# A change to a kernel

A Trainium2 kernel in raw Bass. Each change is traced through the code before it is run; then its result is given, and at the end why.

## The inputs

From the reference program:

~~~python
D_MODEL = 1024
BATCH = 1
SEQ = 512
DEPTH = 2
D_MIX = 1024
M_HEADS = 4
M_HEAD_DIM = 96
M_WIDTH = M_HEADS * M_HEAD_DIM
M_CHUNK = 128
CONV_WIDTH = 4
A_HEADS = 6
A_NOPE = 64
A_ROPE = 32
A_QK_DIM = A_NOPE + A_ROPE
A_V_DIM = 64
A_WIDTH = A_HEADS * A_V_DIM
A_Q_RANK = 256
A_KV_RANK = 128
ROPE_THETA = 10000.0
Q_BLOCK = 128
C_GROUPS = 4
C_GROUP_DIM = 64
C_WIDTH = C_GROUPS * C_GROUP_DIM
C_CHUNK = 128
IN_SIZES = (M_WIDTH, M_WIDTH, M_WIDTH, M_WIDTH, M_HEADS, M_HEADS,
            A_Q_RANK, A_KV_RANK, A_ROPE, C_WIDTH, C_WIDTH)
D_IN = 4 * M_WIDTH + 2 * M_HEADS + A_Q_RANK + A_KV_RANK + A_ROPE + 2 * C_WIDTH
N_GROUPS = 4
EXPERTS_PER_GROUP = 8
N_EXPERTS = N_GROUPS * EXPERTS_PER_GROUP
TOP_K = 2
D_EXPERT = 256
MOE_BLOCK = 256
EPS = 1e-6
N_MEM = 256
HEAD_DIM = 64
ROT_DIM = HEAD_DIM // 4
ROPE_THETA_2 = 500000.0
NEG_INF = -1e30
N_MIXERS = 3
A_HEADS_2 = D_MODEL // HEAD_DIM
A_WIDTH_2 = A_HEADS_2 * HEAD_DIM
A_PATTERNS = ((128, 1), (512, 4), (2048, 16))
def setup_inputs(seed=0):
    out = dict(first_inputs(seed))
    for name, value in second_inputs(seed + 1).items():
        if name != "x":
            out[name + "_2"] = value
    return out
def setup_inputs(seed=0):
    import zlib
    import numpy as np
    out = dict(_drawn_inputs(seed))
    spreads = {}
    factors = {'m_conv_b': 3.65,
     'a_q_norm': 4.406,
     'a_kv_norm': 2.764,
     'a_q_head_norm': 5.742,
     'a_k_head_norm': 4.276,
     'c_v_norm': 8.0,
     'c_b_s': 2.912,
     'ffn_norm': 3.095,
     'b_group': 8.0,
     'b_expert': 5.574,
     'b_lam_q1_2': 64.0,
     'b_lam_k1_2': 64.0,
     'b_lam_q2_2': 200.0,
     'b_lam_k2_2': 8.0,
     'mem_pre_g_2': 3.049,
     'ffn_post_g_2': 3.163,
     'b_sub_g_2': 19.262}
    for name, (base, spread) in spreads.items():
        noise = np.random.default_rng([zlib.crc32(name.encode()), seed]).standard_normal(out[name].shape)
        drawn = base * np.exp(spread * noise) if base else spread * noise
        out[name] = jnp.asarray(drawn.astype(out[name].dtype))
    for name, factor in factors.items():
        out[name] = (out[name] * factor).astype(out[name].dtype)
    return out
~~~

## The kernel

This version passes the check below. Parts that the changes do not touch are left out, as marked.

~~~python
import concourse.bass as bass
from concourse import mybir
from contextlib import ExitStack
P = 128
D = 1024
S = 512
TT = S // P
KC = D // P
LAYERS = 2
BANK = 512
EPS = 1e-6
M_HEADS, M_DIM = 4, 96
# ... lines 13 to 20 left out
C_GROUPS, C_DIM = 4, 64
# ... lines 22 to 39 left out
HD = 64
# ... lines 41 to 63 left out
def program(nc, a):
    f32, i32 = mybir.dt.float32, mybir.dt.int32
    ACT, ALU, AX = mybir.ActivationFunctionType, mybir.AluOpType, mybir.AxisListType
    ds = bass.ds
    V, A, G, T = nc.vector, nc.scalar, nc.gpsimd, nc.tensor
    ctx = ExitStack()
    with ctx:
        def sb(name, width, dt=f32):
            return ctx.enter_context(nc.sbuf_tensor(name, [P, width], dt))
        def sem(name):
            return ctx.enter_context(nc.semaphore(name))
# ... lines 75 to 81 left out
        tmp = sb("tmp", 11264)
        rope = sb("rope", 2 * TT * (A_ROPE // 2 + ROT // 2))
        stat = sb("stat", 256)
# ... lines 85 to 87 left out
        ps = ctx.enter_context(nc.psum_tensor("ps", [P, 8, BANK], f32))
# ... lines 89 to 99 left out
        def view(buf, at, *shape):
            n = 1
            for s in shape:
                n *= s
            v = buf[:, at:at + n]
            if len(shape) == 1:
                return v
            names = "abcd"[:len(shape)]
            left = " ".join(names)
            return v.rearrange(f"p ({left}) -> p {left}", **{k: s for k, s in zip(names, shape)})
        ident = c_("ident")
        cos1, sin1 = view(rope, 0, TT, 16), view(rope, 64, TT, 16)
        cos2, sin2 = view(rope, 128, TT, 8), view(rope, 160, TT, 8)
        done = {e: sem(f"{e}_phase_done") for e in ("pe", "act", "dve", "pool")}
        const_loaded, par_loaded = sem("const_loaded"), [sem("par0_loaded"), sem("par1_loaded")]
        x_loaded, pos_loaded, mem_loaded = sem("x_loaded"), sem("pos_loaded"), sem("mem_loaded")
        pads_zeroed = sem("pads_zeroed")
        ids_loaded, par2_loaded = sem("ids_loaded"), sem("par2_loaded")
        w_loaded = [sem("w_slot0_loaded"), sem("w_slot1_loaded")]
        w_used = sem("w_used")
        bank_full = sem("bank_full")
        bank_read_dve, bank_read_act = sem("bank_read_dve"), sem("bank_read_act")
        staged, turned, qT_ready, kT_ready = sem("staged"), sem("turned"), sem("qT_ready"), sem("kT_ready")
        scores_ready, max_ready, probs_ready = sem("scores_ready"), sem("max_ready"), sem("probs_ready")
        mixed_ready, probsT_full, probsT_ready = sem("mixed_ready"), sem("probsT_full"), sem("probsT_ready")
        out_full, out_read = sem("out_full"), sem("out_read")
        decay_in, decay_ready = sem("decay_in"), sem("decay_ready")
        normed_out, table_zeroed, table_filled, table_read = (
            sem("normed_out"), sem("table_zeroed"), sem("table_filled"), sem("table_read"))
        e_loaded = [sem(f"e{s}_loaded") for s in range(E_SLOTS)]
        e_rows = [sem(f"e{s}_rows") for s in range(E_SLOTS)]
        e_turned = [sem(f"e{s}_turned") for s in range(E_SLOTS)]
        e_rowsT = [sem(f"e{s}_rowsT") for s in range(E_SLOTS)]
        e_up = [sem(f"e{s}_up") for s in range(E_SLOTS)]
        e_silu = [sem(f"e{s}_silu") for s in range(E_SLOTS)]
        e_hidden = [sem(f"e{s}_hidden") for s in range(E_SLOTS)]
        e_hturned = [sem(f"e{s}_hturned") for s in range(E_SLOTS)]
        e_hiddenT = [sem(f"e{s}_hiddenT") for s in range(E_SLOTS)]
        e_down = [sem(f"e{s}_down") for s in range(E_SLOTS)]
        e_copied = [sem(f"e{s}_copied") for s in range(E_SLOTS)]
        e_stored = [sem(f"e{s}_stored") for s in range(E_SLOTS)]
        pair_loaded = [sem("pair0_loaded"), sem("pair1_loaded")]
        out_stored = sem("out_stored")
        count = {}
        def take(engine, what, n=1):
            at = count.get((engine, what), 0)
            count[(engine, what)] = at + n
            return at
# ... lines 148 to 172 left out
        def copier(name, dst, n, gain=None, parts=P):
            def read(bank):
                src = bank[0:parts, 0:n]
# ... lines 176 to 181 left out
        def turn_jobs(src, chunks, tiles=TT, width=P):
# ... lines 183 to 189 left out
        def turn(name, eng, src, dst, chunks, gain=None, tiles=TT):
# ... lines 191 to 198 left out
        def project(name, eng, lhs, widths, dst, tiles=TT, kc=KC, beside=()):
# ... lines 200 to 225 left out
        def norm(name, eng, src, xn, dst, gain, tiles=TT):
# ... lines 227 to 244 left out
        def attention(name, eng, cfg):
            steps, units = cfg["steps"], cfg["units"]
            n_u = len(units)
            c0, b0 = take(name, "att_step", steps), take(name, "att_unit", steps * n_u)
# ... lines 249 to 260 left out
            qs, ks = room(TT, qd), room(kt, qd)
            qT, kT = room(nq, S), room(nq, kt * P)
            score = [room(S), room(S)]
            prob = [room(S), room(S)]
            probT = [room(TT, P), room(TT, P)]
            nmax, rsum, rinvs = stat[:, 16:18], stat[:, 20:24], stat[:, 24:28]
            scale, mask = cfg["scale"], cfg["mask"]
            k_bank = 7 if nq == 1 else 5
            ahead = nq == 1
            def stage_heads(c):
                if name == "dve":
                    V.tensor_copy(qs, cfg["q"](c))
                    V.tensor_copy(ks, cfg["k"](c)).then_inc(staged, 1)
            def turn_heads(c):
                n = c0 + c + 1
                if name == "dve":
                    eng.wait_ge(turned, n)
                    V.tensor_copy(kT[0:parts], ps[0:parts, k_bank, 0:nq * kt * P]
                                  .rearrange("p (a s) -> p a s", a=nq)).then_inc(kT_ready, 1)
                if name == "pe":
                    eng.wait_ge(staged, n)
                    for j in range(nq):
                        for t in range(TT):
                            T.transpose(ps[0:parts, 6 + j, t * P:(t + 1) * P], qs[:, t, j * parts:(j + 1) * parts], ident)
                    for j in range(nq):
                        for t in range(kt):
                            o = (j * kt + t) * P
                            last = T.transpose(ps[0:parts, k_bank, o:o + P], ks[:, t, j * parts:(j + 1) * parts], ident)
                    last.then_inc(turned, 1)
                if name == "act":
                    eng.wait_ge(turned, n)
                    A.activation(qT[0:parts], ps[0:parts, 6:6 + nq, :], ACT.Copy).then_inc(qT_ready, 1)
            def body(c, more=True):
# ... lines 294 to 300 left out
                def scores(u):
                    lo, hi, t, width = units[u][:4]
                    if u >= 2:
                        eng.wait_ge(max_ready if mask is not None else probs_ready, b + u - 1)
                    for j in range(nq):
                        m = T.matmul(ps[:, u % 2, 0:width], qT[lo:hi, j, t * P:(t + 1) * P], kT[lo:hi, j, 0:width],
                                     start=j == 0, stop=j == nq - 1)
                    m.then_inc(scores_ready, 1)
# ... lines 309 to 316 left out
                def output(u):
                    width, sub = units[u][3], units[u][4]
                    eng.wait_ge(probsT_ready, b + u + 1)
                    if u >= 2:
                        eng.wait_ge(out_read, b + u - 1)
                    ns = width // P
                    for s in range(ns):
                        m = T.matmul(ps[:, 4 + u % 2, 0:cfg["vd"]], probT[u % 2][:, s, :], cfg["v"](c, s, sub),
                                     start=s == 0, stop=s == ns - 1)
                    m.then_inc(out_full, 1)
                def maximum(u):
                    t, width = units[u][2:4]
                    eng.wait_ge(scores_ready, b + u + 1)
                    if u >= 2:
                        eng.wait_ge(probs_ready, b + u - 1)
                    nm = nmax[:, u % 2:u % 2 + 1]
                    if mask is not None:
                        V.scalar_tensor_tensor(out=score[u % 2][:, 0:width], in0=ps[:, u % 2, 0:width], scalar=scale,
                                               in1=mask(t, width), op0=ALU.mult, op1=ALU.add)
                        eng.drain()
                        V.tensor_reduce(nm, score[u % 2][:, 0:width], AX.X, ALU.max, negate=True).then_inc(max_ready, 1)
                    else:
                        V.tensor_reduce(nm, ps[:, u % 2, 0:width], AX.X, ALU.max, negate=True)
                        eng.drain()
                        V.tensor_scalar(nm, nm, scale, None, ALU.mult).then_inc(max_ready, 1)
                def final(u):
                    t, sub = units[u][2], units[u][4]
                    rinv = rinvs[:, u % 4:u % 4 + 1]
                    V.reciprocal(rinv, rsum[:, u % 4:u % 4 + 1])
                    eng.drain()
                    eng.wait_ge(out_full, b + u + 1)
                    V.tensor_scalar(cfg["o"](c, t, sub), ps[:, 4 + u % 2, 0:cfg["vd"]], rinv, None,
                                    ALU.mult).then_inc(out_read, 1)
                def expo(u):
                    width = units[u][3]
                    eng.wait_ge(max_ready, b + u + 1)
                    if u >= 2:
                        eng.wait_ge(probsT_full, b + u - 1)
                    src = ps[:, u % 2, 0:width] if mask is None else score[u % 2][:, 0:width]
                    A.activation(prob[u % 2][:, 0:width], src, ACT.Exp, bias=nmax[:, u % 2:u % 2 + 1],
                                 scale=scale if mask is None else 1.0,
                                 accum_out=rsum[:, u % 4:u % 4 + 1]).then_inc(probs_ready, 1)
                def copyT(u):
                    width = units[u][3]
                    eng.wait_ge(probsT_full, b + u + 1)
                    if u >= 2:
                        eng.wait_ge(out_full, b + u - 1)
                    A.activation(probT[u % 2][:, 0:width // P, :], ps[:, 2 + u % 2, 0:width]
                                 .rearrange("p (a s) -> p a s", s=P), ACT.Copy).then_inc(probsT_ready, 1)
                stages = {"pe": (scores, turn_probs, output), "dve": (maximum, None, final),
# ... lines 367 to 395 left out
        def in_projection(name, eng, l):
            if name == "pool":
                G.memset(qk_pad[:, :, 0:CONV - 1], 0.0).then_inc(pads_zeroed, 1)
# ... lines 399 to 510 left out
        def mlstm(name, eng, l):
            c0 = take(name, "m_step", M_HEADS)
# ... lines 513 to 519 left out
            def body(h):
# ... lines 521 to 531 left out
                if name == "dve":
                    V.tensor_copy(m_q[M], qk_conv[M, ds(h, 1), :].rearrange("p a s -> p (a s)"))
                    V.tensor_copy(m_k[M], qk_conv[M, ds(h + M_HEADS, 1), :].rearrange("p a s -> p (a s)")).then_inc(m_staged, 1)
                if name == "pe":
                    eng.wait_ge(m_staged, n)
                for j in range(TT):
# ... lines 538 to 541 left out
                    if name == "dve":
                        if j >= 2:
                            eng.drain()
                        V.tensor_scalar(m_decay[j % 2][:, 0:width], npeak_bc[:, ds(h, 1), q0:S].rearrange("p a s -> p (a s)"),
                                        u_col[:, j, ds(h, 1)], 0.0, ALU.add, ALU.min).then_inc(m_decay_in, 1)
                        if j >= 1:
                            weigh(j - 1)
                    if name == "act":
                        eng.wait_ge(m_decay_in, b + j + 1)
                        d = m_decay[j % 2][:, 0:width]
                        A.activation(d, d, ACT.Exp).then_inc(m_decayed, 1)
# ... lines 553 to 561 left out
                if name == "dve":
# ... lines 563 to 572 left out
                    V.reciprocal(den, den)
                    eng.drain()
                    for t in range(TT):
                        V.tensor_scalar(mix[:, t, ds(h * M_DIM, M_DIM)], ps[:, 4 + t, 0:M_DIM], den[:, t:t + 1], None, ALU.mult)
                    eng.drain()
            if name in ("pe", "act", "dve"):
                with eng.Fori(0, M_HEADS) as h:
                    body(h)
# ... lines 581 to 594 left out
        def latent_inputs(name, eng, l):
            cq, ckv = proj[:, :, OFF_CQ:OFF_CQ + A_Q_RANK], proj[:, :, OFF_CKV:OFF_CKV + A_KV_RANK]
            junk = view(tmp, 4864, A_Q_RANK)
            if name == "act":
                for t in range(TT):
                    A.activation(junk, cq[:, t, :], ACT.Square, accum_out=stat[:, t:t + 1])
                    eng.drain()
                    A.activation(junk[:, 0:A_KV_RANK], ckv[:, t, :], ACT.Square, accum_out=stat[:, 4 + t:5 + t])
# ... lines 603 to 630 left out
            if name == "pe":
                def job(lhs, w, kc, dst, half, i, t):
                    def run(bank):
                        for k in range(kc):
                            yield T.matmul(bank[:, 0:half], lhs[:, k, t * P:(t + 1) * P], w[:, k, i * half:(i + 1) * half],
# ... lines 636 to 643 left out
            if name == "dve":
# ... lines 645 to 650 left out
                for i, src in enumerate((q_lat, k_lat)):
                    V.tensor_tensor(lat_w, src, src, ALU.mult)
                    eng.drain()
                    V.tensor_reduce(ss[:, i * 24:(i + 1) * 24], lat_w.rearrange("p t (h w) -> p (t h) w", w=A_QK), AX.X, ALU.add)
# ... lines 655 to 659 left out
            if name == "dve":
                for i, (src, gain) in enumerate(((q_lat, "qh_g"), (k_lat, "kh_g"))):
                    heads = src.rearrange("p t (h w) -> p (t h) w", w=A_QK)
# ... lines 663 to 666 left out
                    for t in range(TT):
                        hh = src[:, t, :].rearrange("p (h w) -> p h w", w=A_QK)
# ... lines 669 to 673 left out
        def latent_attention(name, eng, l):
            causal = c_("causal")
            attention(name, eng, dict(
                steps=A_HEADS, qd=A_QK, parts=A_QK, key_tiles=TT, vd=A_V, scale=float(A_QK) ** -0.5,
                q=lambda c: q_lat[:, :, ds(c * A_QK, A_QK)], k=lambda c: k_lat[:, :, ds(c * A_QK, A_QK)],
                v=lambda c, s, sub: kv_lat[:, s, ds(c * A_KV + A_NOPE, A_V)],
                mask=lambda t, width: causal[:, S - width:S],
                o=lambda c, t, sub: mix[:, t, ds(c * A_V + M_WIDTH, A_V)],
                units=[(0, A_QK, t, (t + 1) * P, 0) for t in range(TT)]))
        gate_u, gate_v = proj[:, :, OFF_CU:OFF_CU + C_WIDTH], proj[:, :, OFF_CV:OFF_CV + C_WIDTH]
        def spatial_gating(name, eng, l):
            sq = view(tmp, 0, TT, C_WIDTH)
            ss = stat[:, 0:TT * C_GROUPS]
            if name == "act":
                A.activation(gate_u, gate_u, ACT.Gelu_apprx_tanh)
                A.activation(gate_v, gate_v, ACT.Gelu_apprx_tanh)
                A.activation(proj[:, :, OFF_O:OFF_O + M_WIDTH], proj[:, :, OFF_O:OFF_O + M_WIDTH], ACT.Sigmoid)
            phase(name, eng)
            if name == "dve":
# ... lines 693 to 695 left out
                V.tensor_reduce(ss, sq.rearrange("p t (g w) -> p (t g) w", w=C_DIM), AX.X, ALU.add)
# ... lines 697 to 710 left out
            if name == "pe":
                def job(g):
                    def run(bank):
                        for t in range(TT):
                            yield T.matmul(bank[:, t * C_DIM:(t + 1) * C_DIM], p1(l, "w_s")[:, g * P:(g + 1) * P],
# ... lines 716 to 718 left out
            elif name in ("act", "dve"):
                mixed = view(tmp, 0, C_GROUPS, TT, C_DIM)
                reads = []
                for g in range(C_GROUPS):
                    bias = p1(l, "b_s")[:, g:g + 1]
                    def read(bank, g=g, bias=bias):
                        src = bank[:, 0:TT * C_DIM].rearrange("p (t w) -> p t w", w=C_DIM)
                        if name == "act":
                            return A.activation(mixed[:, g], src, ACT.Identity, bias=bias)
                        return V.tensor_scalar(mixed[:, g], src, bias, None, ALU.add)
# ... lines 729 to 731 left out
            if name == "dve":
                mixed = view(tmp, 0, C_GROUPS, TT, C_DIM)
                for g in range(C_GROUPS):
                    V.tensor_tensor(mix[:, :, M_WIDTH + A_HEADS * A_V + g * C_DIM:M_WIDTH + A_HEADS * A_V + (g + 1) * C_DIM],
                                    gate_u[:, :, g * C_DIM:(g + 1) * C_DIM], mixed[:, g], ALU.mult)
                eng.drain()
        def heads_out(name, eng, l):
            sq = view(tmp, 0, TT, D)
            parts = ((0, M_HEADS, M_DIM), (M_WIDTH, A_HEADS, A_V), (M_WIDTH + A_HEADS * A_V, C_GROUPS, C_DIM))
            if name == "dve":
                V.tensor_tensor(sq, mix, mix, ALU.mult)
                eng.drain()
                for i, (o, h, w) in enumerate(parts):
                    for t in range(TT):
                        V.tensor_reduce(stat[:, i * 24 + t * h:i * 24 + (t + 1) * h],
                                        sq[:, t, o:o + h * w].rearrange("p (h w) -> p h w", w=w), AX.X, ALU.add)
# ... lines 748 to 775 left out
        def first_max(dve, src, n, hot, at):
            top, cand = view(tmp, at, TT), view(tmp, at + 8, TT, n)
            V.tensor_reduce(top, src, AX.X, ALU.max)
            dve.drain()
            V.tensor_tensor(cand, src, top.unsqueeze(2).to_broadcast([P, TT, n]), ALU.is_equal)
# ... lines 781 to 784 left out
            V.tensor_reduce(top, cand, AX.X, ALU.min)
# ... lines 786 to 788 left out
        def router(name, eng, l):
            w = p1(l, "w_route").rearrange("p (k n) -> p k n", k=KC)
            n = N_GROUPS + N_EXP
            if name == "pe":
                def job(t):
                    def run(bank):
                        for k in range(KC):
                            yield T.matmul(bank[:, 0:n], featv[:, k, t * P:(t + 1) * P], w[:, k, :], start=k == 0, stop=k == KC - 1)
# ... lines 797 to 806 left out
            if name == "dve":
# ... lines 808 to 811 left out
                V.tensor_reduce(c1, g_raw, AX.X, ALU.max)
                eng.drain()
                V.tensor_tensor(g_e, g_raw, c1.unsqueeze(2).to_broadcast([P, TT, 4]), ALU.subtract)
                for g in range(N_GROUPS):
                    pick = g_hot[:, :, g:g + 1].to_broadcast([P, TT, 8])
                    raw = logits[:, :, N_GROUPS + g * 8:N_GROUPS + (g + 1) * 8]
                    bias = p1(l, "exp_b")[:, g * 8:(g + 1) * 8].unsqueeze(1).to_broadcast([P, TT, 8])
                    if g == 0:
                        V.tensor_tensor(e_sel, raw, pick, ALU.mult)
                        V.tensor_tensor(e_b, bias, pick, ALU.mult)
# ... lines 822 to 827 left out
                    V.tensor_tensor(work8, bias, pick, ALU.mult)
# ... lines 829 to 837 left out
                V.tensor_reduce(c1, e_sel, AX.X, ALU.max)
# ... lines 839 to 841 left out
            if name == "act":
                A.activation(g_e, g_e, ACT.Exp)
                A.activation(e_sel, e_sel, ACT.Exp)
            phase(name, eng)
            if name == "dve":
                V.tensor_reduce(s1, g_e, AX.X, ALU.add)
# ... lines 848 to 850 left out
                V.tensor_reduce(gate, g_e, AX.X, ALU.add)
                V.reciprocal(s1, s1)
                eng.drain()
                V.tensor_tensor(gate, gate, s1, ALU.mult)
                for hh, out in ((h1, c1), (h2, c2)):
                    V.tensor_tensor(work8, e_sel, hh, ALU.mult)
                    eng.drain()
                    V.tensor_reduce(out, work8, AX.X, ALU.add)
# ... lines 859 to 861 left out
                V.reciprocal(s2, s2)
# ... lines 863 to 873 left out
            if name == "pe":
                def ejob(t):
                    def run(bank):
                        for s in range(t):
                            yield T.matmul(bank[:, 0:N_EXP], c_("ones"), member[:, s, :], start=s == 0, stop=False)
                        yield T.matmul(bank[:, 0:N_EXP], c_("before"), member[:, t, :], start=t == 0, stop=True)
                    return run
                def ajob(bank):
                    for s in range(TT):
                        yield T.matmul(bank[:, 0:N_EXP], c_("ones"), member[:, s, :], start=s == 0, stop=s == TT - 1)
# ... lines 884 to 889 left out
            if name == "dve":
# ... lines 891 to 893 left out
                for k in range(1, TT):
                    V.tensor_scalar(ends, cnt, float(P * k), None, ALU.is_gt)
# ... lines 896 to 902 left out
                V.tensor_scalar(start, start, float(P), None, ALU.mult)
# ... lines 904 to 907 left out
                for i, hot in enumerate((hot1, hot2)):
                    V.tensor_tensor(hot, hot, slot_of, ALU.mult)
                    eng.drain()
                    V.tensor_reduce(dest[:, i * TT:(i + 1) * TT], hot, AX.X, ALU.add)
# ... lines 912 to 918 left out
                V.tensor_scalar(stat[:, 160:168], low, float(TABLE_W), None, ALU.mult)
# ... lines 920 to 928 left out
                V.tensor_reduce(bf, table, AX.X, ALU.add)
                eng.drain()
                V.tensor_scalar(blk_exp, bf, float(N_EXP - 1), None, ALU.min)
# ... lines 932 to 934 left out
        def share_rows(name, eng, l):
            if name == "pool":
                G.memset(slots_tok, 0)
# ... lines 938 to 964 left out
        def experts(name, eng, l):
# ... lines 966 to 970 left out
            def turn_rows(s, n):
                m = rows_count(s, n)
                eng.wait_ge(e_rows[s], 16 * m)
                for k in range(KC):
                    last = T.transpose(ps[:, k // 4, (k % 4) * P:(k % 4 + 1) * P], e_x[s][:, k * P:(k + 1) * P], ident)
# ... lines 976 to 984 left out
            def gather_rows(s, n, blk):
                m = rows_count(s, n)
                eng.wait_ge(e_turned[s], m)
                G.tensor_copy(e_idx[s], slots_tok[:, ds(blk, 1)])
# ... lines 989 to 991 left out
            def down(s, n):
# ... lines 993 to 995 left out
                for half in range(2):
                    for k in range(2):
                        last = T.matmul(ps[:, 4 + half, :], e_hT[:, k, :], down_w(s)[:, k, half * BANK:(half + 1) * BANK],
                                        start=k == 0, stop=k == 1)
                last.then_inc(e_down[s], 1)
            def store(s, n, blk):
                eng.wait_ge(e_down[s], n + 1)
                eng.wait_ge(e_stored[s], 16 * n)
                A.activation(e_y[s], ps[:, 4:6, :].rearrange("p b n -> p (b n)"), ACT.Copy).then_inc(e_copied[s], 1)
                eng.wait_ge(e_copied[s], n + 1)
                eng.dma_start(a["expert_out"][ds(blk * P, P), :], e_y[s]).then_inc(e_stored[s], 16)
            def body(i, first=False):
                n = i + base
                for s in range(E_SLOTS):
                    blk = i * E_SLOTS + s
                    nxt = (s + 1) % E_SLOTS
                    n_nxt = n if nxt else n + 1
                    if name == "pool":
                        gather_rows(nxt, n_nxt, blk + 1)
                    elif first:
                        turn_work(s, n, blk, nxt, n_nxt, first)
                    else:
                        with eng.If(blk < used):
                            turn_work(s, n, blk, nxt, n_nxt, first)
                        with eng.Else():
                            turn_passed(s, n, blk, nxt, n_nxt)
            def turn_passed(s, n, blk, nxt, n_nxt):
# ... lines 1023 to 1036 left out
                if name == "act":
# ... lines 1038 to 1041 left out
                    eng.dma_start(a["expert_out"][ds((blk - 1) * P, P), :], e_y[s2]).then_inc(e_stored[s2], 16)
            def turn_work(s, n, blk, nxt, n_nxt, first):
                if name == "sp":
                    eng.wait_ge(e_down[s], n)
                    e = eng.value_load(blk_exp[0:1, ds(blk, 1)], min_val=0, max_val=N_EXP - 1)
                    eng.dma_start(e_w[s][:, 0:KC * 2 * D_EXP], a["w13"][l, ds(e, 1), :, :].rearrange("a p n -> p (a n)")).then_inc(e_loaded[s], 16)
                    eng.dma_start(e_w[s][:, KC * 2 * D_EXP:], a["w2"][l, ds(e, 1), :, :].rearrange("a p n -> p (a n)")).then_inc(e_loaded[s], 16)
                if name == "pe":
                    eng.wait_ge(e_loaded[s], 32 * n)
                    eng.wait_ge(e_rowsT[s], rows_count(s, n) + 1)
                    for k in range(KC):
                        m = T.matmul(ps[:, 2, :], e_xT[s][:, k, :], up_w(s)[:, k, :], start=k == 0, stop=k == KC - 1)
# ... lines 1054 to 1057 left out
                    for k in range(2):
                        m = T.transpose(ps[:, 3, k * P:(k + 1) * P], e_h[:, k * P:(k + 1) * P], ident)
# ... lines 1060 to 1067 left out
                if name == "act":
                    eng.wait_ge(e_up[s], n + 1)
                    A.activation(e_sg, ps[:, 2, 0:D_EXP], ACT.Silu).then_inc(e_silu[s], 1)
# ... lines 1071 to 1078 left out
            body(0, first=True)
            used = None if name == "pool" else eng.value_load(turns_used[0:1, 0:1], min_val=2, max_val=N_BLK + 1)
            with eng.Fori(1, E_STEPS) as i:
                body(i)
# ... lines 1083 to 1105 left out
        qkv = view(big, 0, TT, 3 * D)
        def rotate_partial(name, eng, l):
            half = ROT // 2
            if name == "dve":
                for t in range(TT):
                    hh = qkv[:, t, 0:2 * D].rearrange("p (h w) -> p h w", w=HD)
                    n = 2 * D // HD
                    c, s = (r[:, t, :].unsqueeze(1).to_broadcast([P, n, half]) for r in (cos2, sin2))
                    work = [view(tmp, k * n * half, n, half) for k in range(4)]
                    rotate(eng, hh[:, :, 0:half], hh[:, :, half:ROT], c, s, work, half)
            phase(name, eng)
        def dilated(name, eng, l):
            m = c_("dilated").rearrange("p (t s) -> p t s", t=TT)
            attention(name, eng, dict(
                steps=KC, qd=P, parts=P, key_tiles=TT, vd=HD, scale=float(HD) ** -0.5,
                q=lambda c: qkv[:, :, ds(c * P, P)], k=lambda c: qkv[:, :, ds(c * P + D, P)],
                v=lambda c, s, sub: qkv[:, s, ds(c * P + 2 * D + sub * HD, HD)],
                mask=lambda t, width: m[:, t, :],
                o=lambda c, t, sub: qkv[:, t, ds(c * P + sub * HD, HD)],
# ... lines 1125 to 1130 stand in the diff
            if name == "dve":
                V.tensor_tensor(lam[:, 0, :], lam[:, 0, :], lam[:, 1, :], ALU.mult)
                V.tensor_tensor(lam[:, 2, :], lam[:, 2, :], lam[:, 3, :], ALU.mult)
                eng.drain()
                V.tensor_reduce(stat[:, 201:202], lam[:, 0, :], AX.X, ALU.add)
                V.tensor_reduce(stat[:, 202:203], lam[:, 2, :], AX.X, ALU.add)
            phase(name, eng)
            if name == "act":
                A.activation(pair, pair, ACT.Exp)
            phase(name, eng)
            if name == "dve":
                V.tensor_tensor(neg_lam, stat[:, 202:203], stat[:, 201:202], ALU.subtract)
# ... lines 1143 to 1256 stand in the diff
            small, scaled = stat[:, 64:96], stat[:, 96:128]
            if name == "dve":
                V.tensor_scalar(sq, o, 1e15, -1e15, ALU.min, ALU.max)
                eng.drain()
                V.tensor_tensor(sq, sq, sq, ALU.mult)
                eng.drain()
                V.tensor_reduce(small, sq.rearrange("p t (h w) -> p (t h) w", w=P), AX.X, ALU.add)
                eng.drain()
                V.tensor_scalar(sq, o, 2.0 ** -66, None, ALU.mult)
                eng.drain()
                V.tensor_tensor(sq, sq, sq, ALU.mult)
                eng.drain()
                V.tensor_reduce(scaled, sq.rearrange("p t (h w) -> p (t h) w", w=P), AX.X, ALU.add)
                eng.drain()
                V.tensor_scalar(stat[:, 136:168], scaled, 2.0 ** -60, None, ALU.is_ge)
                V.tensor_scalar(stat[:, 168:200], scaled, 2.0 ** -4, None, ALU.is_lt)
# ... lines 1273 to 1275 left out
            if name == "pool":
                half = stat[:, 255:256]
                G.tensor_scalar(small, small, 1.0 / P, EPS, ALU.mult, ALU.add)
                G.tensor_scalar(scaled, scaled, 1.0 / P, None, ALU.mult)
                eng.drain()
                G.tensor_tensor(out=small, in0=small, in1=bcast(half, [P, 32]), op=ALU.pow)
                G.tensor_tensor(out=scaled, in0=scaled, in1=bcast(half, [P, 32]), op=ALU.pow)
# ... lines 1283 to 1301 left out
        def add_normed(name, eng, y, gain):
            sq, scaled = view(tmp, 4096, D), view(tmp, 5120, TT, D)
            ss = stat[:, 0:TT]
            if name == "act":
                for t in range(TT):
                    A.activation(sq, y[:, t, :], ACT.Square, accum_out=ss[:, t:t + 1])
# ... lines 1308 to 1320 left out
        def mixer(name, eng, l):
            project(name, eng, featv, [512] * 6, qkv)
            rotate_partial(name, eng, l)
            if l == 0:
                dilated(name, eng, l)
                turn(name, eng, qkv, featv, KC)
            else:
                differential(name, eng, l)
                turn(name, eng, qkv, featv, KC, bcast(p2(l, "sub_g"), [P, KC]))
# ... lines 1330 to 1335 left out
        def memory_attention(name, eng, l):
# ... lines 1337 to 1344 left out
            attention(name, eng, dict(
                steps=X_HEADS, qd=X_DIM, parts=P, key_tiles=MT, vd=X_DIM, scale=float(X_DIM) ** -0.5, mask=None,
                q=lambda c: q_mem[:, :, ds(c * X_DIM, X_DIM)], k=lambda c: kv_mem[:, :, ds(c * X_DIM, X_DIM)],
                v=lambda c, s, sub: kv_mem[:, s, ds(c * X_DIM + D, X_DIM)],
                o=lambda c, t, sub: q_mem[:, t, ds(c * X_DIM, X_DIM)],
# ... lines 1350 to 1356 left out
        def feed_forward(name, eng, l):
            for blk in range(FC // 2):
                n = take(name, "ring")
# ... lines 1360 to 1362 left out
                for i in range(2):
                    k = 2 * blk + i
                    gb, ub = (2 * k) % 8, (2 * k + 1) % 8
                    if name == "pe":
                        if k >= 4:
                            eng.wait_ge(ff_mult, l * FC + k - 3)
                        for bank, o in ((gb, 0), (ub, 256)):
                            for kk in range(KC):
                                m = T.matmul(ps[:, bank, :], w[:, kk, o + i * P:o + (i + 1) * P], featv[:, kk, :],
                                             start=kk == 0, stop=kk == KC - 1)
                        m.then_inc(ff_full, 1)
                    if name == "act":
# ... lines 1375 to 1377 left out
                        A.activation(ff_gate[k % 2], ps[:, gb, :], ACT.Silu).then_inc(ff_silu, 1)
# ... lines 1379 to 1385 left out
            while done_k < FC:
                n = take(name, "ring")
                part = min(4, FC - done_k)
                if name == "pe":
                    w = ring_slot(n, part, D)
                    eng.wait_ge(w_loaded[n % 2], 16 * (n // 2 + 1))
                    for j in range(part):
                        k = done_k + j
                        for t in range(TT):
                            for half in range(2):
                                T.matmul(ps[:, 2 * t + half, :], hidden[:, k, t * P:(t + 1) * P],
# ... lines 1397 to 1400 left out
            for t in range(TT):
                src = ps[:, 2 * t:2 * t + 2, :].rearrange("p b n -> p (b n)")
                if name == "dve" and t % 2 == 0:
                    V.tensor_copy(ff_out[:, t, :], src)
                if name == "act" and t % 2 == 1:
                    A.activation(ff_out[:, t, :], src, ACT.Copy)
            phase(name, eng)
            add_normed(name, eng, ff_out, p2(l, "ffn_post"))
        def rotary(name, eng):
# ... lines 1410 to 1418 left out
            if name == "pool":
                G.memset(stat[:, 255:256], -0.5)
# ... lines 1421 to 1449 left out
            if name == "act":
                A.activation(rope[:, 0:2 * (n1 + n2)], ang, ACT.Sin)
            phase(name, eng)
        moe_phase = []
        def run(name, eng):
# ... lines 1455 to 1472 left out
                if name == "pe":
                    moe_phase.append((count[("pe", "phase")], count[("pe", "ring")]))
                fill_table(name, eng, l)
                experts(name, eng, l)
                phase(name, eng)
                combine(name, eng, l)
            if name == "pool":
                for i in range(2):
                    eng.dma_start(par[i][:, 0:PAR2_W], a["par2"][i]).then_inc(par2_loaded, 16)
                eng.wait_ge(par2_loaded, 32)
            phase(name, eng)
            for l in range(LAYERS):
                norm(name, eng, x, view(tmp, 0, TT, D), featv, p2(l, "mix_g"))
                mixer(name, eng, l)
                memory_attention(name, eng, l)
                norm(name, eng, x, view(tmp, 0, TT, D), featv, p2(l, "ffn_g"))
# ... lines 1489 to 1497 stand in the diff
        def _(pe):
            pe.wait_ge(const_loaded, 16)
            for s in range(E_SLOTS):
                pe.sem_inc(e_turned[s], 1)
                pe.sem_inc(e_up[s], 1)
                pe.sem_inc(e_hturned[s], 1)
                pe.sem_inc(e_down[s], 1)
            run("pe", pe)
        @block.vector
        def _(dve):
            dve.wait_ge(const_loaded, 16)
            for s in range(E_SLOTS):
                dve.sem_inc(e_rowsT[s], 1)
                dve.sem_inc(e_hidden[s], 1)
                dve.sem_inc(e_hiddenT[s], 1)
            run("dve", dve)
# ... lines 1514 to 1531 left out
        def _(sp):
# ... lines 1533 to 1535 left out
            def load(src, kc, width):
# ... lines 1537 to 1539 left out
                sp.dma_start(ring_slot(n, kc, width), src).then_inc(w_loaded[n % 2], 16)
                n += 1
            def load_columns(src, widths, kc=KC):
                at = 0
                for width in widths:
                    load(src[:, :, at:at + width], kc, width)
# ... lines 1546 to 1569 left out
def host_layout(inp):
# ... lines 1571 to 1582 left out
    def per_part(vec, n):
        return vec.reshape(-1, n).T
# ... lines 1585 to 1591 left out
    lnc = np.where(times > 0, np.log(np.maximum(times, 1)), -1e30).astype(np.float32)
# ... lines 1593 to 1597 left out
    consts = pack(CONSTS, CONST_W, dict(
        ident=np.eye(P), ones=np.ones((P, P)), before=(i < j) * 1.0, upto=(i <= j) * 1.0, causal=causal,
        dilated=lnc, iota=rep(np.arange(N_EXP)), blocks=rep(np.arange(N_BLK)), pick=pick, freq1=rep(f1), freq2=rep(f2)))
    w_in = v["w_in"]
    cut = np.cumsum([0, 384, 384, 384, 384, 4, 4, 256, 128, 32, 256, 256])
# ... lines 1603 to 1606 left out
    for l in range(LAYERS):
        par1.append(pack(PAR1, PAR1_W, dict(
# ... lines 1609 to 1611 left out
            gate_b=v["m_gate_bias"][l].reshape(2, M_HEADS).T,
            cq_g=per_part(v["a_q_norm"][l], P), ckv_g=per_part(v["a_kv_norm"][l], P),
            qh_g=rep(v["a_q_head_norm"][l]), kh_g=rep(v["a_k_head_norm"][l]), cv_g=rep(v["c_v_norm"][l]),
            w_s=v["c_w_s"][l].transpose(2, 0, 1), b_s=v["c_b_s"][l].T,
# ... lines 1616 to 1632 left out
    return dict(
        x=np.ascontiguousarray(v["x"].reshape(S, D)),
        positions=np.ascontiguousarray(v["positions"].reshape(TT, P).T.astype(np.int32)),
        tok_id=np.ascontiguousarray(np.arange(S, dtype=np.int32).reshape(TT, P).T),
# ... lines 1637 to 1659 left out
~~~

## The check

Each version is built for the chip and then run in the instruction-level simulator with its race detector on. The run must end, and the outputs must be finite and agree with the reference within bounds. A version can fail by a data race, a semaphore race, a deadlock, NaN or inf, wrong values, a read of memory that it has not written, or a refusal by the build. The simulator fills memory that was never written with NaN and refuses most reads of bytes that still belong to an earlier tile. The race detector takes semaphore waits and drains, with what follows from them, as order. Queue order serves between TensorE's matmuls and transposes, except in the row-tile case below; on another engine it does not order a compute instruction's write after an earlier compute instruction's read, whatever the distance. It also counts as data races, when nothing orders them, two engines on one PSUM bank and 32-partition quadrant, reads included; two matmuls from different row tiles of one tiling mode into one bank and quadrant; and two Pool instructions in which different Q7 cores both read or both write the same 16 partitions, the cores being counted from each operand's start partition. A wait on an engine's compute instruction covers its earlier compute instructions. Most reads of SBUF or PSUM bytes last written under another tensor's name are refused, padding included.

## Change 1, to the kernel above

~~~diff
--- before.py
+++ after.py
@@ -1125,6 +1125,135 @@
                 units=[(sub * HD, (sub + 1) * HD, t, S, sub) for sub in range(2) for t in range(TT)]))
         neg_lam = stat[:, 200:201]
         sub_ss = view(stat, 204, TT * KC)
+        UNITS = KC * TT
+        d_qT, d_kT = [view(tmp, i * 1024, S) for i in range(2)], [view(tmp, i * 1024 + 512, S) for i in range(2)]
+        d_prob = [view(tmp, 2048 + i * 1024, 2, S) for i in range(4)]
+        d_diff = [view(tmp, 6144 + i * 512, S) for i in range(2)]
+        d_probT = [view(tmp, 7168 + i * 512, TT, P) for i in range(3)]
+        d_nmax, d_rsum, d_rinv = view(stat, 0, 4, 2), view(stat, 8, 4, 2), view(stat, 16, 4, 2)
+        def differential_pe(pe):
+            def turn_q(c):
+                if c:
+                    pe.wait_ge(d_kT_ready, c)
+                for t in range(TT):
+                    m = T.transpose(ps[:, 7, t * P:(t + 1) * P], qkv[:, t, c * P:(c + 1) * P], ident)
+                m.then_inc(d_q_turned, 1)
+            def turn_k(c):
+                pe.wait_ge(d_qT_ready, c + 1)
+                for t in range(TT):
+                    m = T.transpose(ps[:, 7, t * P:(t + 1) * P], qkv[:, t, D + c * P:D + (c + 1) * P], ident)
+                m.then_inc(d_k_turned, 1)
+            def scores(n):
+                c, t = divmod(n, TT)
+                if t == 0:
+                    pe.wait_ge(d_kT_ready, c + 1)
+                if n >= 2:
+                    pe.wait_ge(d_probs, n - 1)
+                for j in range(2):
+                    h = slice(j * HD, (j + 1) * HD)
+                    m = T.matmul(ps[:, (n % 2) * 2 + j, :], d_qT[c % 2][h, t * P:(t + 1) * P], d_kT[c % 2][h, :],
+                                 start=True, stop=True)
+                m.then_inc(d_scores, 1)
+            def turn_diff(n):
+                pe.wait_ge(d_mixed, n + 1)
+                if n:
+                    pe.wait_ge(d_probT_ready, n)
+                for s in range(TT):
+                    m = T.transpose(ps[:, 4, s * P:(s + 1) * P], d_diff[n % 2][:, s * P:(s + 1) * P], ident)
+                m.then_inc(d_turned, 1)
+            def output(n):
+                c, t = divmod(n, TT)
+                pe.wait_ge(d_probT_ready, n + 1)
+                if n >= 2:
+                    pe.wait_ge(d_read, n - 1)
+                for s in range(TT):
+                    m = T.matmul(ps[:, 5 + n % 2, 0:P], d_probT[n % 3][:, s, :], qkv[:, s, 2 * D + c * P:2 * D + (c + 1) * P],
+                                 start=s == 0, stop=s == TT - 1)
+                m.then_inc(d_out, 1)
+            turn_q(0)
+            turn_k(0)
+            for i in range(UNITS + 3):
+                if i < UNITS:
+                    scores(i)
+                if 0 <= i - 2 < UNITS:
+                    turn_diff(i - 2)
+                if i % TT == 1 and i // TT + 1 < KC:
+                    turn_q(i // TT + 1)
+                if i % TT == 2 and i // TT + 1 < KC:
+                    turn_k(i // TT + 1)
+                if 0 <= i - 3 < UNITS:
+                    output(i - 3)
+        def differential_dve(dve):
+            def keys(c):
+                dve.wait_ge(d_k_turned, c + 1)
+                if c >= 2:
+                    dve.wait_ge(d_scores, (c - 1) * TT)
+                V.tensor_copy(d_kT[c % 2], ps[:, 7, :]).then_inc(d_kT_ready, 1)
+            def maximum(n):
+                dve.wait_ge(d_scores, n + 1)
+                if n >= 4:
+                    dve.wait_ge(d_probs, n - 3)
+                V.tensor_reduce(d_nmax[:, n % 4, :], ps[:, (n % 2) * 2:(n % 2) * 2 + 2, :], AX.X, ALU.max,
+                                negate=True).then_inc(d_max, 1)
+            def invert(n):
+                dve.wait_ge(d_probs, n + 1)
+                if n >= 4:
+                    dve.wait_ge(d_weighed, n - 3)
+                V.reciprocal(d_rinv[:, n % 4, :], d_rsum[:, n % 4, :]).then_inc(d_inverted, 1)
+            def mixed(n):
+                dve.wait_ge(d_weighed, n + 1)
+                if n >= 2:
+                    dve.wait_ge(d_turned, n - 1)
+                V.scalar_tensor_tensor(out=d_diff[n % 2], in0=d_prob[n % 4][:, 0, :], scalar=d_rinv[:, n % 4, 0:1],
+                                       in1=d_prob[n % 4][:, 1, :], op0=ALU.mult, op1=ALU.add).then_inc(d_mixed, 1)
+            def finish(n):
+                c, t = divmod(n, TT)
+                dve.wait_ge(d_out, n + 1)
+                V.tensor_copy(qkv[:, t, c * P:(c + 1) * P], ps[:, 5 + n % 2, 0:P]).then_inc(d_read, 1)
+            keys(0)
+            for i in range(UNITS + 4):
+                if i < UNITS:
+                    maximum(i)
+                if 0 <= i - 1 < UNITS:
+                    invert(i - 1)
+                if i % TT == 2 and i // TT + 1 < KC:
+                    keys(i // TT + 1)
+                if 0 <= i - 2 < UNITS:
+                    mixed(i - 2)
+                if 0 <= i - 4 < UNITS:
+                    finish(i - 4)
+        def differential_act(act):
+            def queries(c):
+                act.wait_ge(d_q_turned, c + 1)
+                if c >= 2:
+                    act.wait_ge(d_scores, (c - 1) * TT)
+                A.activation(d_qT[c % 2], ps[:, 7, :], ACT.Copy, scale=float(HD) ** -0.5).then_inc(d_qT_ready, 1)
+            def expo(n):
+                act.wait_ge(d_max, n + 1)
+                if n >= 4:
+                    act.wait_ge(d_mixed, n - 3)
+                for j in range(2):
+                    op = A.activation(d_prob[n % 4][:, j, :], ps[:, (n % 2) * 2 + j, :], ACT.Exp, bias=d_nmax[:, n % 4, j:j + 1],
+                                      accum_out=d_rsum[:, n % 4, j:j + 1])
+                op.then_inc(d_probs, 1)
+            def copy_diff(n):
+                act.wait_ge(d_turned, n + 1)
+                if n >= 3:
+                    act.wait_ge(d_out, n - 2)
+                A.activation(d_probT[n % 3], ps[:, 4, :].rearrange("p (s q) -> p s q", s=TT), ACT.Copy).then_inc(d_probT_ready, 1)
+            queries(0)
+            for i in range(UNITS + 2):
+                if i < UNITS:
+                    expo(i)
+                if i % TT == 1 and i // TT + 1 < KC:
+                    queries(i // TT + 1)
+                if 0 <= i - 2 < UNITS:
+                    copy_diff(i - 2)
+        def differential_pool(pool):
+            for n in range(UNITS):
+                pool.wait_ge(d_inverted, n + 1)
+                G.tensor_scalar(d_prob[n % 4][:, 1, :], d_prob[n % 4][:, 1, :], d_rinv[:, n % 4, 1:2], neg_lam,
+                                ALU.mult, ALU.mult).then_inc(d_weighed, 1)
         def differential(name, eng, l):
             lam = p2(1, "lam").rearrange("p (a w) -> p a w", a=4)
             pair = stat[:, 201:203]
@@ -1143,114 +1272,14 @@
                 eng.drain()
                 V.tensor_scalar(neg_lam, neg_lam, -LAM_INIT, None, ALU.add)
             phase(name, eng)
-            c0, b0 = take(name, "diff_step", KC), take(name, "diff_unit", KC * TT)
-            qs, ks = view(tmp, 0, TT, P), view(tmp, 512, TT, P)
-            qT, kT = view(tmp, 1024, S), view(tmp, 1536, S)
-            prob = [view(tmp, 2048 + i * 1024, 2, S) for i in range(2)]
-            diff = [view(tmp, 4096 + i * 512, S) for i in range(2)]
-            probT = [view(tmp, 5120 + i * 512, TT, P) for i in range(2)]
-            nmax = view(stat, 16, 2, 2)
-            rsum = view(stat, 20, 2, 2)
-            scale = float(HD) ** -0.5
-            def stage_heads(c):
-                if name == "dve":
-                    V.tensor_copy(qs, qkv[:, :, ds(c * P, P)])
-                    V.tensor_copy(ks, qkv[:, :, ds(c * P + D, P)]).then_inc(d_staged, 1)
-            def turn_heads(c):
-                n = c0 + c + 1
-                if name == "dve":
-                    eng.wait_ge(d_turned, n)
-                    V.tensor_copy(kT, ps[:, 7, :]).then_inc(d_kT, 1)
-                if name == "pe":
-                    eng.wait_ge(d_staged, n)
-                    for bank, src in ((6, qs), (7, ks)):
-                        for t in range(TT):
-                            m = T.transpose(ps[:, bank, t * P:(t + 1) * P], src[:, t, :], ident)
-                    m.then_inc(d_turned, 1)
-                if name == "act":
-                    eng.wait_ge(d_turned, n)
-                    A.activation(qT, ps[:, 6, :], ACT.Copy).then_inc(d_qT, 1)
-            def body(c, more=True):
-                n, b = c0 + c + 1, b0 + c * TT
-                if name == "pe":
-                    eng.wait_ge(d_qT, n)
-                    eng.wait_ge(d_kT, n)
-                def scores(t):
-                    if t >= 2:
-                        eng.wait_ge(d_probs, b + t - 1)
-                    for j in range(2):
-                        m = T.matmul(ps[:, (t % 2) * 2 + j, :], qT[j * HD:(j + 1) * HD, t * P:(t + 1) * P],
-                                     kT[j * HD:(j + 1) * HD, :], start=True, stop=True)
-                    m.then_inc(d_scores, 1)
-                def maximum(t):
-                    eng.wait_ge(d_scores, b + t + 1)
-                    if t >= 2:
-                        eng.wait_ge(d_probs, b + t - 1)
-                    for j in range(2):
-                        V.tensor_reduce(nmax[:, t % 2, j:j + 1], ps[:, (t % 2) * 2 + j, :], AX.X, ALU.max, negate=True)
-                    eng.drain()
-                    V.tensor_scalar(nmax[:, t % 2, :], nmax[:, t % 2, :], scale, None, ALU.mult).then_inc(d_max, 1)
-                def expo(t):
-                    eng.wait_ge(d_max, b + t + 1)
-                    if t >= 2:
-                        eng.wait_ge(d_mixed, b + t - 1)
-                    for j in range(2):
-                        m = A.activation(prob[t % 2][:, j, :], ps[:, (t % 2) * 2 + j, :], ACT.Exp, bias=nmax[:, t % 2, j:j + 1],
-                                         scale=scale, accum_out=rsum[:, t % 2, j:j + 1])
-                    m.then_inc(d_probs, 1)
-                def mixed(t):
-                    eng.wait_ge(d_probs, b + t + 1)
-                    if t >= 2:
-                        eng.wait_ge(d_full, b + t - 1)
-                    r = rsum[:, t % 2, :]
-                    V.reciprocal(r, r)
-                    eng.drain()
-                    V.tensor_scalar(r[:, 1:2], r[:, 1:2], neg_lam, None, ALU.mult)
-                    V.tensor_scalar(diff[t % 2], prob[t % 2][:, 0, :], r[:, 0:1], None, ALU.mult)
-                    eng.drain()
-                    V.scalar_tensor_tensor(out=diff[t % 2], in0=prob[t % 2][:, 1, :], scalar=r[:, 1:2], in1=diff[t % 2],
-                                           op0=ALU.mult, op1=ALU.add).then_inc(d_mixed, 1)
-                def turn_diff(t):
-                    eng.wait_ge(d_mixed, b + t + 1)
-                    if t >= 1:
-                        eng.wait_ge(d_probT, b + t)
-                    for s in range(TT):
-                        m = T.transpose(ps[:, 4, s * P:(s + 1) * P], diff[t % 2][:, s * P:(s + 1) * P], ident)
-                    m.then_inc(d_full, 1)
-                def copyT(t):
-                    eng.wait_ge(d_full, b + t + 1)
-                    if t >= 2:
-                        eng.wait_ge(d_out, b + t - 1)
-                    A.activation(probT[t % 2], ps[:, 4, :].rearrange("p (a s) -> p a s", s=P), ACT.Copy).then_inc(d_probT, 1)
-                def output(t):
-                    eng.wait_ge(d_probT, b + t + 1)
-                    if t >= 1:
-                        eng.wait_ge(d_read, b + t)
-                    for s in range(TT):
-                        m = T.matmul(ps[:, 5, 0:P], probT[t % 2][:, s, :], qkv[:, s, ds(c * P + 2 * D, P)],
-                                     start=s == 0, stop=s == TT - 1)
-                    m.then_inc(d_out, 1)
-                def final(t):
-                    eng.wait_ge(d_out, b + t + 1)
-                    V.tensor_scalar(qkv[:, t, ds(c * P, P)], ps[:, 5, 0:P], 1.0, None, ALU.mult).then_inc(d_read, 1)
-                stages = {"pe": ((0, scores), (2, turn_diff), (3, output)), "dve": ((0, maximum), (1, mixed), (3, final)),
-                          "act": ((0, expo), (2, copyT))}[name]
-                for u in range(TT + 3):
-                    for lag, stage in stages:
-                        if 0 <= u - lag < TT:
-                            stage(u - lag)
-                        if name == "pe" and lag == 0 and u == TT - 1 and more:
-                            turn_heads(c + 1)
-                    if u == 1 and more:
-                        stage_heads(c + 1)
-                    if u == TT - 1 and more and name != "pe":
-                        turn_heads(c + 1)
-            if name in ("pe", "act", "dve"):
-                stage_heads(0)
-                turn_heads(0)
-                with eng.Fori(0, KC - 1) as c:
-                    body(c)
-                body(KC - 1, more=False)
+            if name == "pe":
+                differential_pe(eng)
+            if name == "dve":
+                differential_dve(eng)
+            if name == "act":
+                differential_act(eng)
+            if name == "pool":
+                differential_pool(eng)
             phase(name, eng)
             o = qkv[:, :, 0:D]
             sq = view(tmp, 0, TT, D)
@@ -1489,9 +1518,10 @@
                 feed_forward(name, eng, l)
         m_staged, m_scores, m_decay_in = sem("m_staged"), sem("m_scores"), sem("m_decay_in")
         m_decayed, m_weighed, m_out = sem("m_decayed"), sem("m_weighed"), sem("m_out")
-        d_staged, d_turned, d_qT, d_kT = sem("d_staged"), sem("d_turned"), sem("d_qT"), sem("d_kT")
-        d_scores, d_max, d_probs, d_mixed = sem("d_scores"), sem("d_max"), sem("d_probs"), sem("d_mixed")
-        d_full, d_probT, d_out, d_read = sem("d_full"), sem("d_probT"), sem("d_out"), sem("d_read")
+        d_q_turned, d_qT_ready, d_k_turned, d_kT_ready = sem("d_q_turned"), sem("d_qT_ready"), sem("d_k_turned"), sem("d_kT_ready")
+        d_scores, d_max, d_probs, d_inverted = sem("d_scores"), sem("d_max"), sem("d_probs"), sem("d_inverted")
+        d_weighed, d_mixed, d_turned, d_probT_ready = sem("d_weighed"), sem("d_mixed"), sem("d_turned"), sem("d_probT_ready")
+        d_out, d_read = sem("d_out"), sem("d_read")
         ff_full, ff_silu, ff_mult = sem("ff_full"), sem("ff_silu"), sem("ff_mult")
         block = ctx.enter_context(nc.Block())
         @block.tensor
~~~

### Trace

1. Hunks in order.
   - Hunk 1 adds after `sub_ss`: `UNITS = KC * TT` = 32, and tmp views `d_qT`, `d_kT` (0 to 2048), `d_prob` x4 (2048 to 6144), `d_diff` x2 (6144 to 7168), `d_probT` x3 (7168 to 8704).
   - It adds stat views `d_nmax` 0 to 8, `d_rsum` 8 to 16, `d_rinv` 16 to 24.
   - It adds `differential_pe` (banks 0-3 scores, 4 diff transposes, 5/6 outputs, 7 q and k transposes), `differential_dve`, `differential_act`, `differential_pool`.
   - Hunk 2 removes the staged loop body with its takes and `Fori`, and calls the four new functions.
   - Hunk 3 replaces the `d_*` semaphores with fourteen new ones.

2. Space and names. tmp ends at 8704 of 11264 columns. stat 0 to 24 does not meet `neg_lam` at 200. `differential` runs only for l == 1 in `mixer`, so counters from zero without `take` are met once. The semaphores are bound before the block functions run. Space and naming close.

3. Bank 7 and the head buffers. `turn_q(c)` waits `d_kT_ready >= c`, so `keys(c-1)` has read bank 7. `turn_k(c)` waits `d_qT_ready >= c + 1`, so `queries(c)` has read it. `queries(c)` and `keys(c)` wait `d_scores >= (c - 1) * TT`; for c = 2 that is 4, which covers units 0 to 3, the last users of slot 0. At c = 7 it is 24, which covers chunk 5. `scores` at t = 0 waits `d_kT_ready >= c + 1`, and the q side was met by PE inside `turn_k`. No unordered access here.

4. Score banks. Could `scores(2)` overwrite banks 0 and 1 while they are read? It waits `d_probs >= 1`, which is `expo(0)`, and `expo(0)` waited `d_max >= 1`, which is `maximum(0)`. Both readers are done. The two matmuls of a unit use row tiles 0 and 64 but write different banks (0 and 1, or 2 and 3), and each bank always takes the same row tile, so the row-tile bank clash that the Trainium skill's PSUM page names does not arise.

5. Stat slots. Does `invert(4)` write `d_rinv` slot 0 while `mixed(0)` on the same engine still reads it? `invert(4)` waits `d_probs >= 5`; `expo(4)` waited `d_mixed >= 1`. The chain orders `mixed(0)` first, and `d_weighed >= 1` covers Pool's read. `mixed(n)` reads `d_rinv` written by DVE itself; the path `d_inverted` to Pool to `d_weighed` orders that. `expo(4)` rewrites `d_rsum` and `d_prob` slot 0 after `d_mixed >= 1`, which covers the earlier `invert(0)`. These close.

6. Pool operand legality. `G.tensor_scalar` takes SBUF operands only: `d_prob`, `d_rinv` and `neg_lam` are views of tmp and stat. GpSimd touches no PSUM. Every Pool instruction starts at partition 0, so each core keeps its own 16 partitions. Values: prob1 is scaled by 1/sum1 and -lambda, then prob0 by 1/sum0 is added; the query copy carries the scale once, so the exponent uses scale 1. The formula holds.

7. Output side. `output(2)` waits `d_read >= 1`, which is `finish(0)` on bank 5. `copy_diff(3)` waits `d_out >= 1`, so `d_probT[0]` is free. `turn_diff(1)` waits `d_probT_ready >= 1`, so bank 4 has been read. `finish` overwrites the q columns of chunk c, whose only reader, `turn_q(c)`, is earlier on PE than the counted output. These close too.

8. Progress, first trips. Does every wait get its increment in the order that the streams issue?
   - Before the loops: PE `turn_q(0)`; ACT `queries(0)`; PE `turn_k(0)` gives `d_k_turned` = 1; DVE `keys(0)` gives `d_kT_ready` = 1.
   - i = 0: PE `scores(0)`, DVE `maximum(0)`, ACT `expo(0)`: `d_scores`, `d_max`, `d_probs` reach 1.
   - i = 1: PE `scores(1)`, then `turn_q(1)` (waits `d_kT_ready >= 1`, met). DVE `maximum(1)`, `invert(0)`. Pool weighs unit 0, so `d_weighed` = 1. ACT `expo(1)`, `queries(1)`, so `d_qT_ready` = 2.
   - i = 2, PE: `scores(2)` waits `d_probs >= 1`, met. Next in its text is `if 0 <= i - 2 < UNITS:` / `turn_diff(i - 2)`, so `turn_diff(0)`, whose first line is `pe.wait_ge(d_mixed, n + 1)`, that is `d_mixed >= 1`.
   - i = 2, DVE: `maximum(2)` is met by `scores(2)`; `invert(1)` is met by `expo(1)`. Next is `if i % TT == 2 and i // TT + 1 < KC:` / `keys(i // TT + 1)`. Here 2 % 4 == 2 and 1 < 8, so `keys(1)` issues and waits `d_k_turned >= 2`.

9. Who supplies the two values at i = 2? `d_mixed` is incremented only by `mixed`. `mixed(0)` stands after `keys(1)` in the same DVE trip (`if 0 <= i - 2 < UNITS:` / `mixed(i - 2)`), and no earlier trip calls it because i - 2 is negative. `d_k_turned` is incremented only by `turn_k`. So far only `turn_k(0)` has run, giving 1; `turn_k(1)` is issued by `if i % TT == 2 ...` in PE trip 2, after `turn_diff(0)`. PE waits for `mixed(0)`, which sits behind DVE's wait for `turn_k(1)`, which sits behind PE's wait. The cycle has two members.

10. Could either engine get past its blocked wait? Both waits are instructions in an engine's own stream, and the architecture page of the Trainium skill gives each engine its own stream and program counter, with semaphores as the only coupling. TensorE's reorder window, by the TensorE page, only pulls LDWEIGHTS ahead; matmuls stay in program order, so the transposes of `turn_k(1)` do not overtake. No other engine increments either semaphore: ACT raises `d_qT_ready`, `d_probs` and `d_probT_ready`, and Pool raises `d_weighed`. Nothing breaks the cycle.

11. The other streams at that point. ACT runs `expo(2)` and then waits in `copy_diff(0)` for `d_turned >= 1`. Pool weighs unit 1 after `invert(1)` and then waits for `d_inverted >= 3`. Both stop behind the same pair. A middle trip, i = 6, would pair `turn_diff(4)` with `keys(2)` in the same way, but it is never reached.

12. Weighing. Buffer reuse, banks and stat slots are ordered by semaphore chains, and the operands look legal, so no race or refusal precedes the stall in the printed lines. The cycle of steps 8 to 10 depends on program order alone and is met on every schedule at the third unit of the differential mixer. The forecast is a hang in which PE waits on `d_mixed` and DVE on `d_k_turned`.

Verdict before the run: it deadlocks (chance of passing: 3 in 100).

### Result

The version deadlocked.

~~~text
DeadlockException: Deadlock detected!
simulate(): machine quiescent with 52 timeline(s) still parked — deadlock:
  core 0 I-12167: parked on SemWait { wait: SyncWait { sync_type: semaphore, id: 192, ant_name: Some("d_turned"), wait_mode: sem_ge_imm, wait_value: Some(1), wait_reg: None }, receive_overhead_ns: 8 }
  core 0 I-13912: parked on SemWait { wait: SyncWait { sync_type: semaphore, id: 189, ant_name: Some("d_inverted"), wait_mode: sem_ge_imm, wait_value: Some(3), wait_reg: None }, receive_overhead_ns: 35 }
[cut]
~~~

## Trying a fix

Step 9 found the fault. The printed waits are step 11's followers: `d_turned` at 1 is `copy_diff(0)`, `d_inverted` at 3 is Pool's third unit. The cut message hides the PE and DVE waits. The repair has to issue `mixed` before `keys` in each trip.

~~~diff
--- before.py
+++ after.py
@@ -1217,8 +1217,8 @@
                 if 0 <= i - 1 < UNITS:
                     invert(i - 1)
+                if 0 <= i - 2 < UNITS:
+                    mixed(i - 2)
                 if i % TT == 2 and i // TT + 1 < KC:
                     keys(i // TT + 1)
-                if 0 <= i - 2 < UNITS:
-                    mixed(i - 2)
                 if 0 <= i - 4 < UNITS:
                     finish(i - 4)
~~~

`mixed(0)` now needs only `d_weighed` at 1, so `turn_diff(0)` and `turn_k(1)` run and `keys(1)` follows; `scores(4)` still finds `d_kT_ready` at 2. Trips 6 to 26 repeat this order. No count or buffer changes, and `mixed` and `keys` share no bytes. The remaining risk is a race or wrong value that the stall hid; the chains of steps 3 to 7 speak against one. Chance of passing: 88 in 100.

The patched version passed the check.

The pass confirms that the cycle is gone and that no fault hidden by the stall fails the check; the patched version was not run on a chip. The patch cures the fault. It gives up only the text order of `keys` before `mixed` in a trip, which could not run past trip 2. The repair did not have to be made on DVE, as the try has it: on PE, `turn_k` issued ahead of `turn_diff` would break the same cycle (not run).

## Why change 1 failed

Each engine runs its own stream in program order and is coupled to the others only by semaphores, as the overview page of the Trainium skill has it, so a wait also holds back every increment behind it. Before the change, PE ran `turn_heads(c + 1)` right after the last `scores`, ahead of that trip's `turn_diff`, and DVE ran it after that trip's `mixed`. By the same rule a chip would hang too (not run).

The trace in hindsight. The verdict of a deadlock was right. Steps 8 and 9 decided it by tracing trip 2 on PE and DVE, and step 11 foresaw both parked waits that the message prints. The pass of the patched version bears out, for the simulator only, the closures of steps 3 to 7 on bank 7, score banks, stat slots, Pool operands and the output side. The trace named no second fault. Its remark in step 11 that trip 6 pairs `turn_diff(4)` with `keys(2)` in the same way agrees with the code, and the one reordering cures that and every later chunk.

To carry over. When a kernel is rewritten as per-engine unrolled loops, write out, for every engine, the trips in which the optional stages fire, and check that no engine waits on a value whose producer sits, directly or through other engines, behind a wait for something later in the waiting engine's own stream.
